# Start-up of the first layer: order of input loads, block turns and splits, and lower-bound arithmetic around the first projection products

A Trainium2 kernel in Tile, reviewed for correctness before it was run.

## The reference

~~~python
import math
import jax, jax.numpy as jnp
from jax import lax
import numpy as np
D_MODEL = 1024
BATCH = 1
SEQ = 1024
DEPTH = 2
N_A_LAYERS = DEPTH // 2
N_B_LAYERS = DEPTH - N_A_LAYERS
HG_HEADS = 8
HG_DIM = D_MODEL // HG_HEADS
HG_CHUNK = 32
SW_Q_HEADS = 16
SW_KV_HEADS = 4
SW_HEAD_DIM = D_MODEL // SW_Q_HEADS
SW_GROUP = SW_Q_HEADS // SW_KV_HEADS
SW_WINDOW = 128
REL_BUCKETS = 32
REL_MAX_DIST = 128
FFN_DIM = 2816
CONV_WIDTH = 3
ALPHA = (2.0 * DEPTH) ** 0.25
BETA = (8.0 * DEPTH) ** -0.25
LN_EPS = 1e-5
RMS_EPS = 1e-6
kernel_name = "yoco_hgrn2_swa_sink_convffn"
def layer_norm(x, g, b):
    xf = x.astype(jnp.float32)
    mu = xf.mean(-1, keepdims=True)
    var = jnp.square(xf - mu).mean(-1, keepdims=True)
    y = (xf - mu) * lax.rsqrt(var + LN_EPS) * g.astype(jnp.float32) + b.astype(jnp.float32)
    return y.astype(x.dtype)
def hgrn2_chunkwise(q, k, v, log_f):
    B, S, H, Dk = q.shape
    Dv = v.shape[-1]
    n = S // HG_CHUNK
    def chunks(a):
        return a.reshape(B, n, HG_CHUNK, H, a.shape[-1]).transpose(1, 0, 3, 2, 4)
    qc, kc, vc = chunks(q), chunks(k), chunks(v)
    bc = jnp.cumsum(chunks(log_f), axis=3)
    causal = jnp.tril(jnp.ones((HG_CHUNK, HG_CHUNK), dtype=bool))[:, :, None]
    def step(state, inp):
        q_, k_, v_, b_ = inp
        o_inter = jnp.einsum('bhtk,bhkv->bhtv', q_ * jnp.exp(b_), state)
        diff = b_[:, :, :, None, :] - b_[:, :, None, :, :]
        decay = jnp.where(causal, jnp.exp(jnp.minimum(diff, 0.0)), 0.0)
        scores = jnp.einsum('bhtsk,bhsk->bhts', q_[:, :, :, None, :] * decay, k_)
        o = o_inter + jnp.einsum('bhts,bhsv->bhtv', scores, v_)
        b_last = b_[:, :, -1, :]
        k_dec = k_ * jnp.exp(b_last[:, :, None, :] - b_)
        state = jnp.exp(b_last)[..., None] * state + jnp.einsum('bhsk,bhsv->bhkv', k_dec, v_)
        return state, o
    state0 = jnp.zeros((B, H, Dk, Dv), jnp.float32)
    _, o = lax.scan(step, state0, (qc, kc, vc, bc))
    return o.transpose(1, 0, 3, 2, 4).reshape(B, S, H, Dv)
def hgrn2_mixer(h, w_in, lower_bound, g_norm_w, w_out):
    B, S, D = h.shape
    q, f, i, g = jnp.split(h @ w_in, 4, axis=-1)
    def heads(a):
        return a.reshape(B, S, HG_HEADS, HG_DIM).astype(jnp.float32)
    lb = lower_bound.astype(jnp.float32).reshape(HG_HEADS, HG_DIM)
    fg = lb + (1.0 - lb) * jax.nn.sigmoid(heads(f))
    o = hgrn2_chunkwise(jax.nn.silu(heads(q)), 1.0 - fg, heads(i), jnp.log(fg))
    o = o * lax.rsqrt(jnp.mean(jnp.square(o), -1, keepdims=True) + RMS_EPS)
    o = o * g_norm_w.astype(jnp.float32) * jax.nn.silu(heads(g))
    return o.reshape(B, S, D).astype(h.dtype) @ w_out
def t5_causal_bucket(dist):
    exact = REL_BUCKETS // 2
    d = jnp.maximum(dist, 1).astype(jnp.float32)
    log_b = exact + (jnp.log(d / exact) / math.log(REL_MAX_DIST / exact)
                     * (REL_BUCKETS - exact)).astype(jnp.int32)
    return jnp.where(dist < exact, dist, jnp.minimum(log_b, REL_BUCKETS - 1))
def banded_bias_and_mask(rel_table, n_blocks):
    t = jnp.arange(SW_WINDOW)[:, None] + SW_WINDOW
    s = jnp.arange(2 * SW_WINDOW)[None, :]
    dist = t - s
    bias = rel_table[t5_causal_bucket(jnp.maximum(dist, 0))].transpose(2, 0, 1)
    band = (dist >= 0) & (dist < SW_WINDOW)
    has_prev = (jnp.arange(n_blocks) > 0)[:, None, None]
    mask = band[None] & (has_prev | (s >= SW_WINDOW)[None])
    return bias, mask
def swa_sink_mixer(h, k, v, w_q, sinks, bias, mask, w_out):
    B, S, D = h.shape
    nb = S // SW_WINDOW
    q = (h @ w_q).reshape(B, nb, SW_WINDOW, SW_KV_HEADS, SW_GROUP, SW_HEAD_DIM)
    def with_prev(a):
        ab = a.reshape(B, nb, SW_WINDOW, SW_KV_HEADS, SW_HEAD_DIM)
        prev = jnp.pad(ab, ((0, 0), (1, 0), (0, 0), (0, 0), (0, 0)))[:, :-1]
        return jnp.concatenate([prev, ab], axis=2)
    kk, vv = with_prev(k), with_prev(v)
    scale = SW_HEAD_DIM ** -0.5
    logits = jnp.einsum('bntgrd,bnsgd->bngrts', q, kk).astype(jnp.float32) * scale
    logits = logits + bias.astype(jnp.float32).reshape(SW_KV_HEADS, SW_GROUP, SW_WINDOW, 2 * SW_WINDOW)
    logits = jnp.where(mask[None, :, None, None], logits, -jnp.inf)
    sink = sinks.astype(jnp.float32).reshape(1, 1, SW_KV_HEADS, SW_GROUP, 1)
    m = jnp.maximum(logits.max(-1), sink)
    p = jnp.exp(logits - m[..., None])
    denom = p.sum(-1) + jnp.exp(sink - m)
    o = jnp.einsum('bngrts,bnsgd->bntgrd', p, vv.astype(jnp.float32))
    o = o / jnp.moveaxis(denom, -1, 2)[..., None]
    return o.reshape(B, S, D).astype(h.dtype) @ w_out
def conv_ffn(h, w_in, conv_w, conv_b, w_out):
    u = h @ w_in
    C = u.shape[-1]
    u = lax.conv_general_dilated(u, conv_w[:, None, :], window_strides=(1,),
                                 padding=[(CONV_WIDTH - 1, 0)],
                                 dimension_numbers=('NWC', 'WIO', 'NWC'),
                                 feature_group_count=C) + conv_b
    a, b = jnp.split(u, 2, axis=-1)
    return (jax.nn.silu(a) * b) @ w_out
def setup_inputs(seed: int = 0) -> dict:
    key = jax.random.key(seed)
    ks = jax.random.split(key, 24)
    D, F = D_MODEL, FFN_DIM
    kv_dim = SW_KV_HEADS * SW_HEAD_DIM
    nrm = jax.random.normal
    x = nrm(ks[0], (BATCH, SEQ, D), jnp.float32)
    hgrn_w_in = nrm(ks[1], (N_A_LAYERS, D, 4 * D), jnp.float32) * D ** -0.5
    hgrn_w_in = hgrn_w_in.at[..., 2 * D:3 * D].multiply(BETA)
    hgrn_lb_logits = nrm(ks[2], (N_A_LAYERS + 1, D), jnp.float32) * 0.5
    hgrn_gnorm_w = 1.0 + 0.02 * nrm(ks[3], (N_A_LAYERS, HG_DIM), jnp.float32)
    hgrn_w_out = nrm(ks[4], (N_A_LAYERS, D, D), jnp.float32) * D ** -0.5 * BETA
    swa_w_q = nrm(ks[5], (N_B_LAYERS, D, D), jnp.float32) * D ** -0.5
    swa_sinks = nrm(ks[6], (N_B_LAYERS, SW_Q_HEADS), jnp.float32) * 0.5
    swa_w_out = nrm(ks[7], (N_B_LAYERS, D, D), jnp.float32) * D ** -0.5 * BETA
    shared_w_kv = nrm(ks[8], (D, 2 * kv_dim), jnp.float32) * D ** -0.5
    shared_w_kv = shared_w_kv.at[:, kv_dim:].multiply(BETA)
    rel_bias = nrm(ks[9], (REL_BUCKETS, SW_Q_HEADS), jnp.float32) * 0.5
    ffn_w_in = nrm(ks[10], (DEPTH, D, 2 * F), jnp.float32) * D ** -0.5 * BETA
    ffn_conv_w = nrm(ks[11], (DEPTH, CONV_WIDTH, 2 * F), jnp.float32) * CONV_WIDTH ** -0.5
    ffn_conv_b = nrm(ks[12], (DEPTH, 2 * F), jnp.float32) * 0.02
    ffn_w_out = nrm(ks[13], (DEPTH, F, D), jnp.float32) * F ** -0.5 * BETA
    ln_mix_g = 1.0 + 0.02 * nrm(ks[14], (DEPTH, D), jnp.float32)
    ln_mix_b = 0.02 * nrm(ks[15], (DEPTH, D), jnp.float32)
    ln_ffn_g = 1.0 + 0.02 * nrm(ks[16], (DEPTH, D), jnp.float32)
    ln_ffn_b = 0.02 * nrm(ks[17], (DEPTH, D), jnp.float32)
    return {"x": x, "hgrn_w_in": hgrn_w_in, "hgrn_lb_logits": hgrn_lb_logits,
            "hgrn_gnorm_w": hgrn_gnorm_w, "hgrn_w_out": hgrn_w_out,
            "swa_w_q": swa_w_q, "swa_sinks": swa_sinks, "swa_w_out": swa_w_out,
            "shared_w_kv": shared_w_kv, "rel_bias": rel_bias,
            "ffn_w_in": ffn_w_in, "ffn_conv_w": ffn_conv_w, "ffn_conv_b": ffn_conv_b,
            "ffn_w_out": ffn_w_out, "ln_mix_g": ln_mix_g, "ln_mix_b": ln_mix_b,
            "ln_ffn_g": ln_ffn_g, "ln_ffn_b": ln_ffn_b}
def reference(x, hgrn_w_in, hgrn_lb_logits, hgrn_gnorm_w, hgrn_w_out,
              swa_w_q, swa_sinks, swa_w_out, shared_w_kv, rel_bias,
              ffn_w_in, ffn_conv_w, ffn_conv_b, ffn_w_out,
              ln_mix_g, ln_mix_b, ln_ffn_g, ln_ffn_b):
    B, S, D = x.shape
    n_blocks = S // SW_WINDOW
    lower_bounds = jnp.cumsum(jax.nn.softmax(hgrn_lb_logits.astype(jnp.float32), axis=0), axis=0)
    bias, mask = banded_bias_and_mask(rel_bias, n_blocks)
    h = x
    k_shared = v_shared = None
    for layer in range(DEPTH):
        if layer < N_A_LAYERS:
            mix = hgrn2_mixer(h, hgrn_w_in[layer], lower_bounds[layer],
                              hgrn_gnorm_w[layer], hgrn_w_out[layer])
        else:
            j = layer - N_A_LAYERS
            mix = swa_sink_mixer(h, k_shared, v_shared, swa_w_q[j], swa_sinks[j],
                                 bias, mask, swa_w_out[j])
        h = layer_norm(ALPHA * h + mix, ln_mix_g[layer], ln_mix_b[layer])
        ff = conv_ffn(h, ffn_w_in[layer], ffn_conv_w[layer], ffn_conv_b[layer], ffn_w_out[layer])
        h = layer_norm(ALPHA * h + ff, ln_ffn_g[layer], ln_ffn_b[layer])
        if layer == N_A_LAYERS - 1:
            k_flat, v_flat = jnp.split(h @ shared_w_kv, 2, axis=-1)
            k_shared = k_flat.reshape(B, S, SW_KV_HEADS, SW_HEAD_DIM)
            v_shared = v_flat.reshape(B, S, SW_KV_HEADS, SW_HEAD_DIM)
    return h
_drawn_inputs = setup_inputs
def setup_inputs(seed=0):
    import zlib
    import numpy as np
    out = dict(_drawn_inputs(seed))
    spreads = {}
    factors = {'hgrn_lb_logits': 4.483,
     'hgrn_gnorm_w': 25.717,
     'swa_sinks': 37.944,
     'rel_bias': 4.733,
     'ffn_conv_b': 8.0}
    for name, (base, spread) in spreads.items():
        noise = np.random.default_rng([zlib.crc32(name.encode()), seed]).standard_normal(out[name].shape)
        drawn = base * np.exp(spread * noise) if base else spread * noise
        out[name] = __import__('jax').numpy.asarray(drawn.astype(out[name].dtype))
    for name, factor in factors.items():
        out[name] = (out[name] * factor).astype(out[name].dtype)
    return out
~~~

## The kernel before

This version passed the check below.

Parts that the change does not touch are left out, as marked.

~~~python
from contextlib import ExitStack, nullcontext
import numpy as np
import concourse.bass as bass
import concourse.tile as tile
from concourse import mybir
from concourse._compat import with_exitstack
from concourse.masks import make_identity
F32 = mybir.dt.float32
F32R = mybir.dt.float32r
U8 = mybir.dt.uint8
AF = mybir.ActivationFunctionType
ALU = mybir.AluOpType
P = 128
S = 1024
D = 1024
NB = S // P
KC = D // P
BL = 32
NH = 8
FF = 2816
NF = FF // P
ALPHA = float(4.0 ** 0.25)
LN_EPS = 1e-5
RMS_EPS = 1e-6
FAR = 3.0e38
BUCKETS = (list(range(16)) + [16] * 3 + [17] * 2 + [18] * 3 + [19] * 3 + [20] * 4 + [21] * 4
# ... lines 27 to 45 left out
class Order:
# ... lines 47 to 53 left out
    def behind(self, us, least):
        return max(self.v - self.t + us, least)
    def spawn(self, gen, delay=0.0):
        task = [self.t + delay, gen]
        self.chains.append(task)
# ... lines 59 to 66 left out
    def later(self, delay, make):
        def one():
            make()
            yield 0.0
        return self.spawn(one(), delay)
    def tick(self):
        for task in sorted(self.chains, key=lambda k: k[0]):
            if task[0] <= self.t:
                self.step(task)
        while self.fill and self.v < self.t + 1.5 and self.fill():
            pass
    def finish(self, tasks):
        for task in tasks:
            while task[1] is not None:
                self.step(task)
@with_exitstack
def trunk(ctx: ExitStack, tc: tile.TileContext, a: dict, out: bass.AP):
    nc = tc.nc
    PS = bass.MemoryType.PSUM
    od = Order()
    EN = mybir.EngineType
    cp = ctx.enter_context(tc.tile_pool(name="cp", bufs=1))
    sm = ctx.enter_context(tc.tile_pool(name="sm", bufs=2))
    sp = ctx.enter_context(tc.tile_pool(name="sp", bufs=1))
    mmp = ctx.enter_context(tc.tile_pool(name="mmp", bufs=4, space=PS))
    axp = ctx.enter_context(tc.tile_pool(name="axp", bufs=2, space=PS))
    drp = ctx.enter_context(tc.tile_pool(name="drp", bufs=1, space=bass.MemoryType.DRAM))
    ident = cp.tile([P, P], F32, name="ident")
    nhalf = cp.tile([P, 1], F32, name="nhalf")
    par = cp.tile([P, 17], F32, name="par")
    cwt = cp.tile([P, 2, 4, 2 * NF], F32, name="cwt")
    lbt = cp.tile([P, 2, NH], F32, name="lbt")
    msk = cp.tile([P, 7 * BL + P], U8, name="msk")
    edge = cp.tile([P, 120], F32, name="edge")
    T = cp.tile([P, 2, KC, S], F32R, name="T")
    Y = cp.tile([P, 8, D], F32, name="Y")
    HL = cp.tile([P, 12, 1024], F32R, name="HL")
    rim = sp.tile([P, 32], F32, name="rim")
    h2d = drp.tile([P, 8, D], F32, name="h2d")
    ynd = drp.tile([P, 8, D], F32, name="ynd")
    gd = drp.tile([P, NF, S], F32, name="gd")
    rbd = drp.tile([16, 2 * P], F32, name="rbd")
    gd1 = drp.tile([2, D], F32, name="gd1")
    nc.gpsimd.dma_start(gd1, a["ln_mix_g"])
    bsd = [drp.tile([P, FF // 256, 2, D], F32, name=f"bsd{l}") for l in range(2)]
    def psmm():
        return mmp.tile([P, 512], F32, name="psmm")
    def psax():
        return axp.tile([P, 1024], F32, name="psax")
# ... lines 116 to 119 left out
    def raw_tail(pool):
        tail["raw"] = [pool.tile([P, 1024], F32, name=f"raw{i}") for i in range(3)]
# ... lines 122 to 177 left out
    def ln_half(tb, i):
        if tb not in half_stats:
            half_stats[tb] = sm.tile([P, 2, 6], F32, name="st", bufs=8)
        nc.vector.bn_stats(half_stats[tb][:, i, :], Y[:, tb, i * 512:(i + 1) * 512])
    def ln_stats(tb):
        st = half_stats.pop(tb)
        mv = sm.tile([P, 2], F32, name="mv")
        rs = sm.tile([P, 1], F32, name="rs")
        nc.vector.bn_aggr(mv, st)
        nc.vector.tensor_scalar(rs, mv[:, 1:2], 1.0, LN_EPS, op0=ALU.mult, op1=ALU.add)
        nc.gpsimd.tensor_tensor(rs, rs, nhalf, op=ALU.pow)
        return mv, rs
    def ln_affine(tb, rows, dst, n=1):
# ... lines 191 to 196 left out
        for hs in parts:
            nc.vector.scalar_tensor_tensor(y[:, hs], y[:, hs], rs, rows[1][:, hs], op0=ALU.mult, op1=ALU.add)
            nc.sync.dma_start(dst(hs), y[:, hs])
    def turn_block(tb):
        ps = psax()
        for kc in range(KC):
# ... lines 203 to 217 left out
    def ln_mid(tb):
        yield 11.0 if tb < 4 else 22.0
        turn_block(tb)
    def row_tiles(tiles, g, b):
        for r, v in zip(tiles, (g, b)):
# ... lines 223 to 244 left out
    def out_proj(us, begun, rows, resid, ff, ln):
# ... lines 246 to 250 left out
        for dh in range(2):
# ... lines 252 to 254 left out
            for tb in range(NB):
# ... lines 256 to 270 left out
                if dh == 1:
                    tasks.append(od.spawn(ln(tb)))
                    od.tick()
        return tasks
# ... lines 275 to 279 left out
    class Up:
        def __init__(self, l, pool, rx):
            self.l, self.rx = l, rx
            self.wv = a["ffn_w_in"][l].rearrange("(kc p) c -> p kc c", p=P)
            self.TX = pool.tile([P, 3, 2, 4, 512], F32R, name="TX")
# ... lines 285 to 353 left out
        def product(self, p, fc, ps):
            TX = self.TX
# ... lines 356 to 400 left out
        def run(self, ready, down):
            od.finish(ready[:4])
            tiles = [psax(), psax()]
            ax = [tiles[i % 2][:, i // 2 * 512:(i // 2 + 1) * 512] for i in range(4)]
            for (p, fc), ps in zip([(p, fc) for p in (4, 5) for fc in range(2)], ax):
                self.product(p, fc, ps)
            od.finish(ready[4:])
            mm = [psmm() for _ in range(4)]
            self.pairs = [mm, ax]
# ... lines 410 to 421 left out
            for fc in range(2, NF):
                if fc > 2:
                    self.weights(fc)
                for p in (1, 2, 6, 7, 4, 5, 3):
                    self.collect(p, fc, self.product(p, fc, banks[n % 8]))
                    n += 1
                    if fc == NF - 1 and p in (1, 6, 4):
                        down.ahead.append(down.operands(0, len(down.ahead)))
    class Down:
        H = NF // 2
        ORDER = [1, 2, 5, 6, 7, 3, 4]
        def __init__(self, l, raw):
            self.last = l == 1
            self.w, self.sums, self.tasks, self.ahead = a["ffn_w_out"][l], bsd[l], [], []
            self.raw = list(raw)
        def begin(self, pool, banks):
            self.banks = banks
            self.R = pool.tile([P, 2, self.H, 512], F32, name="R")
            n = len(self.ahead) % 3
            self.raw = self.raw[:3 - n] + [pool.tile([P, 1024], F32, name="rd")] + self.raw[3 - n:]
        def block_a(self, dst, k, ar, ac):
# ... lines 443 to 449 left out
        def operands(self, i, k):
            p = self.ORDER[i]
            R = self.R[:, :, k, :] if i > 1 else None
# ... lines 453 to 494 left out
        def evacuate(self, p, tb, ps, ln):
# ... lines 496 to 506 left out
            if p in (3, 4):
                task = ln(tb if p == 3 else tb + 4, self)
                if task is not None:
                    self.tasks.append(od.spawn(task))
        def product(self, i, ln):
            p, H = self.ORDER[i], self.H
            banks = self.banks[i % 2]
            hls, late = dict(enumerate(self.ahead)) if i == 0 else {}, H - (4 if p == 4 or self.last and p == 3 else 5)
            if self.last and p == 4:
                late = 0
            held = []
            steps = [(k, tb) for k in range(late) for tb in range(4)]
            for k, tb in steps + [(k, tb) for tb in range(4) for k in range(late, H)]:
                if k not in hls:
                    hls[k] = self.operands(i, k)
                hl = hls[k]
                mm3(banks[tb], lambda j: hl[:, j, 0, tb * P:(tb + 1) * P], lambda j: hl[:, j, 1, :],
                    k == 0, k == H - 1)
                od.tick()
                if k == H - 1:
                    if i < 2:
                        self.later.append(lambda p=p, tb=tb: self.evacuate(p, tb, banks[tb], ln))
                    elif p == 6 or self.last and p == 3:
                        held.append(tb)
                        if tb > 1:
                            self.evacuate(p, held.pop(0), banks[tb - 2], ln)
                    else:
                        self.evacuate(p, tb, banks[tb], ln)
                yield
            for tb in held:
                self.evacuate(p, tb, banks[tb], ln)
        def run(self, end_rows, ln):
            self.later = []
            residual = dict(zip(range(2, 40, 5), (0, 4, 1, 5, 2, 6, 3, 7)))
            for i in range(7):
                for n, _ in enumerate(self.product(i, ln)):
                    tb = residual.get(44 * i + n)
                    if tb is not None:
                        nc.sync.dma_start(Y[:, tb, :], ynd[:, tb, :])
                    if n % 4 == 3 and (i == 0 and n > 36 or i == 1 and n < 20 or i > 1) and self.later:
                        self.later.pop(0)()
                    if i == 5 and n == 20 and end_rows is not None:
                        row_tiles([self.free_rows(j) for j in range(2)], *end_rows)
            return self.tasks
        def free_rows(self, j):
            return self.R[:, 0, 2 * j:2 * j + 2, :].rearrange("p a n -> p (a n)")
    x = a["x"][0]
    w_in = a["hgrn_w_in"][0]
    w_iv = w_in.rearrange("(p kc) c -> p kc c", p=P)
    hgrn_pool = tc.tile_pool(name="hp", bufs=1, reuse_waits="tile")
    with tc.tile_pool(name="t", bufs=1, reuse_waits="tile") as raws, hgrn_pool as hp:
        raw_tail(raws)
        def ig_load(h, u):
            return load(lambda r: [(r.rearrange("p (k g c) -> p k g c", k=4, g=2)[:, :, g, :],
                                    w_iv[:, 4 * u:4 * u + 4, (2 + g) * D + h * P:(2 + g) * D + (h + 1) * P])
                                   for g in range(2)])
        def ig_split(raw, eng=None):
            return split_raw(raw, eng).rearrange("p h (k c) -> p h k c", k=4)
        def qf_load(h, g):
            c0 = g * D + h * P
            return load(lambda r: [(r.rearrange("p (k c) -> p k c", k=KC), w_iv[:, :, c0:c0 + P])])
        def qf_split(raw, eng=None):
            return split_raw(raw, eng).rearrange("p h (k c) -> p h k c", k=KC)
        VG = {-1: hp.tile([P, NB, 2, P], F32, name="VG", bufs=2)}
        values_in, soon, gated = [-1], [], {}
        def values(h, tb, ps):
            vg = VG[h][:, tb]
            nc.scalar.copy(vg, ps[:, 256:].rearrange("p (g c) -> p g c", g=2))
            yield 0.9
            nc.vector.tensor_tensor(vg, vg, ps[:, :256].rearrange("p (g c) -> p g c", g=2), op=ALU.add)
            od.vec(0.45)
            if tb == NB - 1:
                values_in[0] = h
            if tb % 2:
                G = VG[h][:, tb - 1:tb + 1, 1, :]
                sg = hp.tile([P, 2, P], F32, name="sg")
                yield 0.7
                nc.scalar.activation(sg, G, AF.Sigmoid)
                yield 0.8
                nc.vector.tensor_tensor(G, G, sg, op=ALU.mult)
                od.vec(0.4)
        def first_values(ps):
            pv = ps.rearrange("p (t g c) -> p t g c", t=2, g=2)
            vg = VG[0][:, :2]
            nc.scalar.activation(vg[:, :, 1, :], pv[:, :, 1, :], AF.Sigmoid)
            nc.scalar.copy(vg[:, :, 0, :], pv[:, :, 0, :])
            yield 1.4
            nc.vector.tensor_tensor(vg[:, :, 1, :], vg[:, :, 1, :], pv[:, :, 1, :], op=ALU.mult)
            od.vec(0.4)
        def ig_block(h, us, tp, ahead=None):
            if tp == 0:
                VG[h] = hp.tile([P, NB, 2, P], F32, name="VG", bufs=2)
            if ahead:
                ps = psmm()
                first_rows(us, ps, ahead)
                soon.append(od.spawn(first_values(ps)))
                gated[h] = soon[-1:]
            for tb in () if ahead else (2 * tp, 2 * tp + 1):
                ps, ts = psmm(), slice(tb * P, (tb + 1) * P)
                for kc in range(KC):
                    w = us[kc // 4]
                    nc.tensor.matmul(ps, T[:, 0, kc, ts], w[:, :, kc % 4, :], start=kc == 0, stop=False)
                    nc.tensor.matmul(ps[:, :256], T[:, 1, kc, ts], w[:, 0, kc % 4, :], start=False, stop=kc == KC - 1)
                    od.t += 0.347
                    od.tick()
                soon.append(od.spawn(values(h, tb, ps)))
                gated.setdefault(h, []).append(soon[-1])
                od.tick()
        def soon_all(left=0):
            while len(soon) > left:
                od.finish([soon.pop(0)])
        def ig_first(raw):
            hl = hl_at(ring["hl"] % 6)
            ring["hl"] += 1
            by_gate = lambda t: t.rearrange("p (k g c) -> p k g c", k=4, g=2)
            for g in range(2):
                nc.vector.tensor_copy(by_gate(hl[:, 0])[:, :, g, :], by_gate(raw)[:, :, g, :])
            low_part(hl[:, 1], raw, hl[:, 0], nc.gpsimd)
            return hl.rearrange("p h (k c) -> p h k c", k=4)
        def ig_second(raw):
            hl = hl_at(ring["hl"] % 6)
            ring["hl"] += 1
            for k in range(2):
                nc.scalar.copy(hl[:, 0, 512 * k:512 * (k + 1)], raw[:, 512 * k:512 * (k + 1)])
            low_part(hl[:, 1], raw, hl[:, 0], None)
            return hl.rearrange("p h (k c) -> p h k c", k=4)
        def first_rows(us, ps, ahead):
            for i in range(2):
                passes = [(0, 0, 0), (1, 0, 0), (0, 0, 1), (1, 0, 1), (0, 1, 0), (0, 1, 1)] if i == 0 else [
                    (0, 0, 0), (0, 0, 1), (0, 1, 0), (0, 1, 1), (1, 0, 0), (1, 0, 1)]
                for n, (x, w, u) in enumerate(passes):
                    for k in range(4):
                        nc.tensor.matmul(ps[:, i * 256:(i + 1) * 256], T[:, x, 4 * u + k, i * P:(i + 1) * P], us[u][:, w, k, :],
                                         start=n + k == 0, stop=n == 5 and k == 3)
                        od.t += 256 / 2365.0
                    if i == 0 and n == 3 or i == 1 and n in (1, 3):
                        next(ahead, None)
                    od.tick()
        still = Y[:, 7, :P]
        nc.vector.memset(still, 0.0)
        make_identity(nc, ident)
        nc.gpsimd.memset(nhalf, -0.5)
        one = hp.tile([P, P], F32, name="one")
        nc.gpsimd.memset(one, 1.0)
        A = hp.tile([P, NB, P], F32, name="A")
        nc.gpsimd.memset(A, 0.0)
        Ab = hp.tile([P, NB, BL], F32, name="Ab")
        nc.gpsimd.memset(Ab, 0.0)
        with tc.tile_pool(name="ep", bufs=1, reuse_waits="tile") as ep:
            pr = ep.tile([17, P], F32, name="pr")
            def x_load(tb):
                nc.sync.dma_start(Y[:, tb, :], x[tb * P:(tb + 1) * P, :])
            def x_quarters(tb, n):
                quarters(Y[:, tb:tb + n, :].rearrange("p n d -> p (n d)"), x[tb * P:(tb + n) * P, :])
            def x_turn(tb):
                turn_squares(Y[:, tb, :], Y[:, tb - 3, :])
            def x_split(tb):
                split_turned(tb, Y[:, tb - 3, :])
            def x_block(tb):
                ts = slice(tb * P, (tb + 1) * P)
                halves = [psmm() for _ in range(2)]
                for k in range(KC):
                    tr(halves[k // 4][:, k % 4 * P:(k % 4 + 1) * P], Y[:, tb, k::KC])
                for i, ps in enumerate(halves):
                    ks = slice(4 * i, 4 * i + 4)
                    split(T[:, 0, ks, ts], T[:, 1, ks, ts], ps.rearrange("p (k t) -> p k t", k=4))
            def x_pair(tb):
                for t in (tb, tb + 1):
                    yield 0.0
                    x_turn(t)
                    x_split(t)
                    yield 2.0
            warm = sm.tile([P, 1], F32, name="warm")
            mf = hp.tile([P, 7 * BL + P], F32, name="kd")
            nc.gpsimd.dma_start(pr[:16, :], a["hgrn_lb_logits"].rearrange("r (k p) -> (r k) p", p=P))
            nc.gpsimd.dma_start(pr[16:17, :], a["hgrn_gnorm_w"])
            with tc.manual_schedule(engines={EN.PE, EN.SP, EN.Activation, EN.DVE}):
                nc.scalar.activation(warm, nhalf, AF.Exp)
                x_load(0)
                raw0 = ig_load(0, 0)
                raw1 = ig_load(0, 1)
                for tb in range(1, 3):
                    x_load(tb)
                x_quarters(3, 1)
                us = [ig_first(raw0)]
                lm = ep.tile([P, NH], F32, name="lm")
                le = ep.tile([P, 2, NH], F32, name="le")
                idle = psmm()
                for n in (9, 3):
                    for _ in range(n):
                        nc.tensor.matmul(idle[:, :P], still, still, start=True, stop=True)
                    if n == 9:
                        x_block(0)
                us.append(ig_second(raw1))
                def x_first():
                    x_block(1)
                    yield 1.0
                    x_turn(3)
                    turn_block(2)
                    yield 1.2
                    x_split(3)
                def lower_bounds():
                    yield 0.0
                    ps = psmm()
                    nc.tensor.transpose(ps[:, :17], pr, ident[:17, :17])
                    nc.vector.tensor_copy(par, ps[:, :17])
                    nc.vector.tensor_tensor(lm, par[:, 0:8], par[:, 8:16], op=ALU.max)
                    for r in range(2):
                        nc.vector.tensor_tensor(le[:, r, :], par[:, 8 * r:8 * r + 8], lm, op=ALU.subtract)
                    nc.scalar.activation(le, le, AF.Exp)
                    nc.scalar.activation(warm, nhalf, AF.Sigmoid)
                    nc.vector.tensor_tensor(lm, le[:, 0, :], le[:, 1, :], op=ALU.add)
                    nc.vector.reciprocal(lm, lm)
                    nc.vector.tensor_tensor(lbt[:, 0, :], le[:, 0, :], lm, op=ALU.mult)
                    nc.vector.tensor_scalar(lbt[:, 1, :], lbt[:, 0, :], -1.0, 1.0, op0=ALU.mult, op1=ALU.add)
                bounds = od.spawn(lower_bounds(), 4.9)
                ahead = x_first()
                ig_block(0, us, 0, ahead=ahead)
                od.finish([od.spawn(ahead), bounds])
                x_quarters(4, 2)
                raws0 = {"f": qf_load(0, 1)}
                x_quarters(6, 2)
                raws0["q"] = qf_load(0, 0)
                nc.sync.dma_start(mf, a["masks"])
                w0 = {}
                for tp in range(1, NB // 2 - 1):
                    ahead = od.spawn(x_pair(2 * tp + 2), 0.5)
                    ig_block(0, us, tp)
                    od.finish([ahead])
                    soon_all(1)
                w0["f"] = qf_split(raws0["f"])
                ig_block(0, us, NB // 2 - 1)
                w0["q"] = qf_split(raws0["q"])
                soon_all()
                nc.vector.tensor_copy(msk, mf)
        def conv_params():
            yield 330.0
            for l in range(2):
                crs = []
                for k in range(2):
                    crs.append(hp.tile([88, P], F32, name="cr", bufs=2))
                    for j in range(2):
                        q = 2 * k + j
                        src = a["ffn_conv_w"][l, q] if q < 3 else a["ffn_conv_b"][l]
                        nc.scalar.dma_start(crs[k][44 * j:44 * (j + 1), :], src.rearrange("(c p) -> c p", p=P))
                yield 10.0
                for k, cr in enumerate(crs):
                    ps = psmm()
                    nc.tensor.transpose(ps[:, :88], cr, ident[:88, :88])
                    nc.vector.tensor_copy(cwt[:, l, 2 * k:2 * k + 2, :],
                                          ps[:, :88].rearrange("p (a b) -> p a b", a=2))
                    yield 3.0
            rb = hp.tile([32, 16], F32, name="rb")
            nc.scalar.dma_start(rb, a["rel_bias"])
            oh = hp.tile([32, 2 * P], F32, name="oh")
            nc.scalar.dma_start(oh, a["onehot"])
            yield 10.0
            ps = psmm()
            nc.tensor.matmul(ps[:16, :2 * P], rb, oh, start=True, stop=True)
            rl = hp.tile([16, 2 * P], F32, name="rl")
            nc.vector.tensor_scalar(rl, ps[:16, :2 * P], -1.0, None, op0=ALU.mult)
            yield 3.0
            nc.scalar.dma_start(rbd, rl)
        params = od.spawn(conv_params())
        def qf(h, weights):
            qs = hp.tile([P, S], F32, name="qs")
            fg = hp.tile([P, S], F32, name="fg")
            kp = hp.tile([P, S], F32, name="kp", bufs=2)
            for half in range(2):
                ts = slice(half * 512, (half + 1) * 512)
                ps = psmm()
                proj_T(weights["f"], half, ps)
                nc.scalar.activation(fg[:, ts], ps, AF.Sigmoid)
                nc.scalar.activation(fg[:, ts], fg[:, ts], AF.Identity, bias=lbt[:, 0, h:h + 1],
                                     scale=lbt[:, 1, h:h + 1])
                nc.scalar.activation(kp[:, ts], fg[:, ts], AF.Identity, bias=one[:, 0:1], scale=-1.0)
                yield
                ps = psmm()
                proj_T(weights["q"], half, ps)
                nc.scalar.activation(qs[:, ts], ps, AF.Sigmoid)
                def query(ts=ts, ps=ps):
                    nc.vector.tensor_tensor(qs[:, ts], qs[:, ts], ps, op=ALU.mult)
                    od.vec(0.7)
                if half == 0:
                    soon.append(od.later(1.2, query))
                else:
                    query()
                yield
            weights["out"] = qs, fg, kp
        def recur(h, qs, fg, kp):
            qp = hp.tile([P, S], F32, name="qp")
            tot = hp.tile([P, S], F32, name="tot")
            def column_sums(ps, r, n):
                rv = r.rearrange("p (c b t) -> p c b t", b=P // BL, t=n)
                for b in range(P // BL):
                    mm32(ps[b * BL:(b + 1) * BL], one[:, :BL], rv[:, :, b, :], cost=ps.shape[1] / 2400.0,
                         tile_position=(0, b * BL))
            def place(dst, mi, src, view=lambda t: t):
                mask = view(msk[:, mi * BL:(mi + 1) * BL])
                nc.vector.copy_predicated(dst, mask.unsqueeze(1).to_broadcast(list(dst.shape)), src)
                od.vec(0.4)
            def second(v, m):
                return v.rearrange("p c (b u m) -> p c b u m", u=2, m=m)[:, :, :, 1, :]
            def scores(i, pv, K, Q):
                m = 1 << i
                qv = Q.rearrange("p (c s) -> p c s", s=BL)
                pv = pv.rearrange("p c (b m) -> p c b m", m=m)
                for c in range(NB):
                    for b in range(P // BL):
                        o, g = b * BL, c * (P // BL) + b
                        mm32(pv[o:o + BL, c], K[:, g * BL:(g + 1) * BL], second(qv, m)[:, g], cost=0.03,
                             tile_position=(0, o))
                def put():
                    mask = msk[:, (2 + i) * BL:(3 + i) * BL].rearrange("p (b u m) -> p b u m", u=2, m=m)[:, :, 1, :]
                    dst = second(Ab, m)
                    nc.vector.copy_predicated(dst, mask.unsqueeze(1).to_broadcast(list(dst.shape)), pv)
                    od.vec(0.3)
                return put
            def blocks(i, pv, K, Q):
                m = 1 << i
                for c in range(NB):
                    for b in range(P // (2 * m)):
                        t = 2 * m * b + m
                        for o in range(2 * m * b, 2 * m * b + m, BL):
                            mm32(pv[o:o + BL, c, t:t + m], K[:, c * P + o:c * P + o + BL],
                                 Q[:, c * P + t:c * P + t + m], cost=0.03 * m / BL, tile_position=(0, o))
                def put():
                    for b in range(P // (2 * m)):
                        o = 2 * m * b
                        nc.scalar.copy(A[o:o + m, :, o + m:o + 2 * m], pv[o:o + m, :, o + m:o + 2 * m])
                return put
            def stash(i, t):
                halves = lambda v: v.rearrange("p (b u m) -> p b u m", u=2, m=1 << i)
                nc.scalar.copy(halves(t)[:, :, 1, :], halves(qp)[:, :, 1, :])
                nc.scalar.copy(halves(t)[:, :, 0, :], halves(kp)[:, :, 0, :])
                return t
            level = [fg, 0]
            def update(i):
                m = 1 << i
                nb = S // (2 * m)
                Tm, off = level
                qv = qp.rearrange("p (b u m) -> p b u m", u=2, m=m)
                kv = kp.rearrange("p (b u m) -> p b u m", u=2, m=m)
                tv = Tm[:, off:off + 2 * nb].rearrange("p (b u) -> p b u", u=2)
                nc.vector.tensor_tensor(qv[:, :, 1, :], qv[:, :, 1, :],
                                        tv[:, :, 0:1].to_broadcast([P, nb, m]), op=ALU.mult)
                nc.vector.tensor_tensor(kv[:, :, 0, :], kv[:, :, 0, :],
                                        tv[:, :, 1:2].to_broadcast([P, nb, m]), op=ALU.mult)
                noff = 0 if i == 0 else off + 2 * nb
                nc.vector.tensor_tensor(tot[:, noff:noff + nb], tv[:, :, 0], tv[:, :, 1], op=ALU.mult)
                level[:] = tot, noff
                od.vec(1.3 + nb / 700.0)
            yield 0.0
            r0 = hp.tile([P, S], F32, name="St")
            nc.vector.tensor_tensor(r0, qs, kp, op=ALU.mult)
            nc.vector.tensor_tensor(qp, qs, fg, op=ALU.mult)
            od.vec(4.4)
            idle = VG[h - 1].rearrange("p c g d -> p (c g d)")
            r1 = idle[:, S:S + S // 2]
            nc.vector.tensor_tensor(r1, kp[:, 0::2], qp[:, 1::2], op=ALU.mult)
            update(0)
            r2 = hp.tile([P, 2, S // 4, 2], F32, name="kd")
            for j in range(2):
                nc.vector.tensor_tensor(r2[:, j], kp[:, j::4].unsqueeze(2).to_broadcast([P, S // 4, 2]),
                                        qp.rearrange("p (b u) -> p b u", u=4)[:, :, 2:], op=ALU.mult)
            yield od.behind(-1.0, 5.0)
            update(1)
            early = stash(2, idle[:, :S])
            yield od.behind(0.0, 0.5)
            update(2)
            yield od.behind(0.6, 2.1)
            ps = psax()
            chunks = lambda t: t.rearrange("p (c t) -> p c t", c=NB)
            sums0, sums1, sums2 = ps[:, :256], ps[:, 256:384], ps[:, 512:768]
            column_sums(sums0, r0, 32)
            column_sums(sums1, r1, 16)
            column_sums(sums2, r2.rearrange("p j b u -> p (j b u)"), 16)
            puts = [scores(2, chunks(ps[:, 384:512]), early, early), scores(3, chunks(ps[:, 768:896]), kp, qp)]
            update(3)
            early = stash(4, hp.tile([P, S], F32, name="kd"))
# ... lines 887 to 900 left out
            early = stash(6, hp.tile([P, S], F32, name="kd"))
# ... lines 902 to 916 left out
            kd = hp.tile([P, S], F32, name="kd")
# ... lines 918 to 921 left out
            V, G = VG[h][:, :, 0, :], VG[h][:, :, 1, :]
# ... lines 923 to 926 left out
            St = hp.tile([P, NB, P], F32, name="St")
# ... lines 928 to 937 left out
            for c in range(NB):
                cs = slice(c * P, (c + 1) * P)
                mm32(ps[:, cs], A[:, c, :], V[:, c, :], stop=c == 0)
                if c:
                    mm32(ps[:, cs], qp[:, cs], St[:, c, :], start=False)
            od.finish(gated[h])
            og = hp.tile([P, NB, P], F32, name="og")
            pv = ps.rearrange("p (c t) -> p c t", c=NB)
            nc.vector.tensor_tensor(og, pv, G, op=ALU.mult)
            od.vec(1.2)
            values_done[0] = h
            normed.append(od.spawn(norm(h, pv, og)))
        def norm(h, pv, og):
            ss = sm.tile([P, NB], F32, name="ss")
            junk = hp.tile([P, P], F32, name="sq")
# ... lines 953 to 956 left out
            nc.gpsimd.tensor_scalar(ss, ss, 1.0 / P, RMS_EPS, op0=ALU.mult, op1=ALU.add)
            nc.gpsimd.tensor_tensor(ss, ss, nhalf.to_broadcast([P, NB]), op=ALU.pow)
            yield 5.4
            nc.vector.tensor_tensor(og, og, ss.unsqueeze(2).to_broadcast([P, NB, P]), op=ALU.mult)
# ... lines 961 to 1002 left out
        def rest():
            while lowparts:
                lay_low()
            od.finish(old)
            soon[:] = [t for t in soon if t[1] is not None]
            old[:] = soon
# ... lines 1009 to 1045 left out
        with tc.manual_schedule(engines={EN.PE, EN.SP, EN.Activation, EN.DVE, EN.Pool}):
# ... lines 1047 to 1058 left out
            def all_heads():
                h = -1
                while h < NH - 1:
# ... lines 1062 to 1064 left out
                    yield from recur(h, *args)
            task = od.spawn(all_heads())
            w = nw
            for h in range(1, NH):
# ... lines 1069 to 1086 left out
                for tp in range(NB // 2):
# ... lines 1088 to 1090 left out
                    if h == NH - 1 and tp:
                        moved.append(od.spawn(moves(tp - 1), 0.8))
                        if tp == 1:
                            rest()
# ... lines 1095 to 1104 left out
            soon_all()
            od.finish([params] + moved[:2])
            moved.append(od.spawn(moves(NB // 2 - 1), 3.0))
            us = out_us
            begun = []
# ... lines 1110 to 1125 left out
            while values_done[0] < NH - 1:
                od.step(task)
            od.finish(moved)
            while movelows:
                lay_moved()
            od.fill = None
            ps = psax()
            for tb in range(4, 6):
                begun.append(ps[:, (tb - 4) * 512:(tb - 3) * 512])
                out_part(begun[tb], us, tb, range(KC - 1))
            od.finish(normed)
    def ffn(l, begun, us, rows, resid, end_rows, ln):
        with tc.tile_pool(name=f"t{l}", bufs=1, reuse_waits="tile") as pool:
            tail["R"] = pool.tile([P, 3, 1024], F32R, name="HT")
            tail["raw"] = [pool.tile([P, 1024], F32, name=f"rx{i}") for i in range(3)]
            down = Down(l, tail["raw"])
            with tc.tile_pool(name=f"u{l}", bufs=1, reuse_waits="tile") as pu:
# ... lines 1143 to 1145 left out
            with tc.tile_pool(name=f"d{l}", bufs=1, reuse_waits="tile") as pd:
# ... lines 1147 to 1153 left out
    with (tc.tile_pool(name="ta", bufs=1, reuse_waits="tile") as raws,
          tc.tile_pool(name="at", bufs=1, reuse_waits="tile") as at):
        raw_tail(raws)
        Kh = at.tile([P, 2, 2, S], F32R, name="Kh")
        tri = at.tile([P, 2, P], F32, name="tri")
        nc.scalar.dma_start(tri, a["tri"])
        sinks = at.tile([P, P], F32, name="sk")
# ... lines 1161 to 1164 left out
        Kl = at.tile([P, 2, S], F32R, name="Kl")
        Vt = at.tile([P, NB, 256], F32, name="Vt")
# ... lines 1167 to 1192 left out
        W0 = at.tile([P, 2, 4, P], F32, name="W0")
        bfs = {}
        def bias_load(c):
            pp, r = divmod(c, 4)
            bfs[c] = at.tile([P, 2, P], F32, name="bf", bufs=3)
# ... lines 1198 to 1207 left out
        def q_proj(hl):
            qs, done = [], []
            yield qs, done
            for half in range(2):
                q = at.tile([P, 2, 512], F32R, name="q", bufs=3)
# ... lines 1213 to 1230 left out
        class Step:
# ... lines 1232 to 1246 left out
            def take(self):
                Xs = at.tile([P, 2, 2, P + 32], F32, name="X", bufs=4)
# ... lines 1249 to 1263 left out
            def exps(self):
                nm = sm.tile([P, 2, 2], F32, name="nm")
                self.dn = sm.tile([P, 2, 2], F32, name="dn")
                nc.vector.tensor_reduce(nm, self.Xs, axis=mybir.AxisListType.X, op=ALU.min)
                for e in range(2):
                    for jj in range(2):
                        nc.scalar.activation(self.Xs[:, e, jj, :], self.Xs[:, e, jj, :], AF.Exp, bias=nm[:, e, jj:jj + 1],
                                             scale=-1.0, accum_out=self.dn[:, e, jj:jj + 1])
            def shares(self):
# ... lines 1273 to 1316 left out
        with tc.manual_schedule(engines={EN.PE, EN.Activation, EN.DVE, EN.Pool}):
            od.finish(lns[:4])
            k_part(0)
            hl = q_unit(0)
# ... lines 1321 to 1325 left out
            for _ in range(4):
                next(g)
            od.finish(lns[4:6])
            v_part(2)
            while done:
                q_split(*done.pop(0))
            od.finish(lns[6:])
            k_part(1)
            hl = q_unit(1)
# ... lines 1335 to 1339 left out
            nc.scalar.activation(sm.tile([P, 1], F32, name="warm"), nhalf, AF.Exp)
# ... lines 1341 to 1420 left out
_INS = ["x", "hgrn_w_in", "hgrn_lb_logits", "hgrn_gnorm_w", "hgrn_w_out", "swa_w_q", "swa_sinks", "swa_w_out",
        "shared_w_kv", "rel_bias", "ffn_w_in", "ffn_conv_w", "ffn_conv_b", "ffn_w_out",
        "ln_mix_g", "ln_mix_b", "ln_ffn_g", "ln_ffn_b"]
def build(arrays):
    import concourse.bacc as bacc
    nc = bacc.Bacc("TRN2", target_bir_lowering=False, num_devices=1, dynamic_dma_scratch_size=1024)
    aps = {n: nc.dram_tensor(f"in_{n}_dram", v.shape, mybir.dt.from_np(v.dtype), kind="ExternalInput").ap()
           for n, v in arrays.items()}
    out = nc.dram_tensor("out_0_dram", (1, S, D), F32, kind="ExternalOutput").ap()
# ... lines 1430 to 1440 left out
~~~

## The change

The change pipelines the turning of the input blocks by one: each step splits the block turned in the previous step, then turns the next one, so the split no longer follows directly on its own turn. To support this, blocks 4 and 5 are loaded earlier and block 4 is turned during the first rows of products. The lower-bound computation is cut into a logits part, an exponential and a closing part. These are placed at fixed points of the look-ahead generator instead of running as a separately timed task.

~~~diff
--- before.py
+++ after.py
@@ -671,11 +671,11 @@
                     ks = slice(4 * i, 4 * i + 4)
                     split(T[:, 0, ks, ts], T[:, 1, ks, ts], ps.rearrange("p (k t) -> p k t", k=4))
             def x_pair(tb):
                 for t in (tb, tb + 1):
-                    yield 0.0
-                    x_turn(t)
                     x_split(t)
+                    if t < NB - 1:
+                        x_turn(t + 1)
                     yield 2.0
             warm = sm.tile([P, 1], F32, name="warm")
             mf = hp.tile([P, 7 * BL + P], F32, name="kd")
             nc.gpsimd.dma_start(pr[:16, :], a["hgrn_lb_logits"].rearrange("r (k p) -> (r k) p", p=P))
@@ -687,8 +687,9 @@
                 raw1 = ig_load(0, 1)
                 for tb in range(1, 3):
                     x_load(tb)
                 x_quarters(3, 1)
+                x_quarters(4, 2)
                 us = [ig_first(raw0)]
                 lm = ep.tile([P, NH], F32, name="lm")
                 le = ep.tile([P, 2, NH], F32, name="le")
                 idle = psmm()
@@ -697,34 +698,35 @@
                         nc.tensor.matmul(idle[:, :P], still, still, start=True, stop=True)
                     if n == 9:
                         x_block(0)
                 us.append(ig_second(raw1))
-                def x_first():
-                    x_block(1)
-                    yield 1.0
-                    x_turn(3)
-                    turn_block(2)
-                    yield 1.2
-                    x_split(3)
-                def lower_bounds():
-                    yield 0.0
+                def lower_logits():
                     ps = psmm()
                     nc.tensor.transpose(ps[:, :17], pr, ident[:17, :17])
                     nc.vector.tensor_copy(par, ps[:, :17])
                     nc.vector.tensor_tensor(lm, par[:, 0:8], par[:, 8:16], op=ALU.max)
                     for r in range(2):
                         nc.vector.tensor_tensor(le[:, r, :], par[:, 8 * r:8 * r + 8], lm, op=ALU.subtract)
-                    nc.scalar.activation(le, le, AF.Exp)
-                    nc.scalar.activation(warm, nhalf, AF.Sigmoid)
+                def lower_bounds():
                     nc.vector.tensor_tensor(lm, le[:, 0, :], le[:, 1, :], op=ALU.add)
                     nc.vector.reciprocal(lm, lm)
                     nc.vector.tensor_tensor(lbt[:, 0, :], le[:, 0, :], lm, op=ALU.mult)
                     nc.vector.tensor_scalar(lbt[:, 1, :], lbt[:, 0, :], -1.0, 1.0, op0=ALU.mult, op1=ALU.add)
-                bounds = od.spawn(lower_bounds(), 4.9)
+                def x_first():
+                    x_block(1)
+                    x_turn(3)
+                    lower_logits()
+                    yield 1.0
+                    turn_block(2)
+                    nc.scalar.activation(le, le, AF.Exp)
+                    x_split(3)
+                    nc.scalar.activation(warm, nhalf, AF.Sigmoid)
+                    yield 1.2
+                    x_turn(4)
+                    lower_bounds()
                 ahead = x_first()
                 ig_block(0, us, 0, ahead=ahead)
-                od.finish([od.spawn(ahead), bounds])
-                x_quarters(4, 2)
+                od.finish([od.spawn(ahead)])
                 raws0 = {"f": qf_load(0, 1)}
                 x_quarters(6, 2)
                 raws0["q"] = qf_load(0, 0)
                 nc.sync.dma_start(mf, a["masks"])
~~~

## The check

The check is the build for the chip, then a run in the instruction-level simulator with its race detector on. The run must end, and the outputs must be finite and agree with the reference within bounds. The ways it can end:

A. it passes
B. a data race: two accesses to the same memory (SBUF, PSUM or DRAM) that nothing orders, a PSUM bank conflict among them
C. a semaphore race: a wait that different increments can meet, or an increment or clear that is not ordered with a wait and can change what the wait sees
D. deadlock or hang: instructions wait on each other for ever, whether the build finds the cycle, the simulator stops, or the run times out
E. NaN or inf turns up in an output or on the way
F. wrong values: finite, but they differ from the reference by more than the check allows
G. a read of memory that was never written or still holds another tile's data, or an access out of bounds
H. the build refuses the kernel: no space, an operand or instruction that the hardware rules do not allow, or a check of the builder such as low-precision accumulation
I. the chip stops the program with an error

## The review, before the run

The main risk is `Y`, which holds both the loaded blocks and the turned scratch. `x_turn(t)` reads `Y[:, t]` and writes `Y[:, t-3]`; `x_split(t)` reads `Y[:, t-3]`. Each overwritten block must already have been consumed, in emission order.

- `x_turn(3)` overwrites block 0, read by `x_block(0)` before `ig_block` starts.
- `x_turn(4)` overwrites block 1, read by `x_block(1)` at the first `next(ahead, None)`. The turn comes at the third.
- `x_turn(5)` overwrites block 2, read by `turn_block(2)` at the second `next`.
- `x_turn(6)` overwrites block 3, whose reader is `x_turn(3)`.
- `x_turn(7)` overwrites block 4, whose reader is `x_turn(4)`.
- Inside one trip, `x_split(t)` reads `Y[:, t-3]` while `x_turn(t + 1)` touches `t-2` and `t+1`. These are disjoint.

**Loads before reads.** `x_turn(4)` now runs inside `first_rows`. `x_quarters(4, 2)` has moved above `ig_first`, so its DMA is emitted first. `x_turn(6)` is now reached in the first `x_pair`, with `tb` = 4. `x_quarters(6, 2)` is still emitted before that loop, so the earlier turn does not read unwritten bytes. That load also overwrites `still`, but the idle matmuls precede it and Tile tracks the overlap.

**Coverage of T.** Blocks 0 and 1 come from `x_block`, 2 from `turn_block`, and 3 from `x_split(3)` in `x_first`. Blocks 4 and 5 come from the first pair, 6 and 7 from the second. `if t < NB - 1` stops a turn of block 8. Every block is turned once and split once. `od.finish([ahead])` closes each pair before the `ig_block` that reads it: pair 4 and 5 runs with `tp` = 1 and is read at `tp` = 2; pair 6 and 7 is read at `tp` = 3.

**Generator counts.** `first_rows` calls `next` three times: (i=0, n=3), (i=1, n=1) and (i=1, n=3). `x_first` still has two yields, so the third call runs `x_turn(4)` and `lower_bounds()` and exhausts it. The later `od.finish([od.spawn(ahead)])` meets an exhausted generator, as in the old version. `x_block(1)` is still emitted before the i=1 products read T columns 128 to 255.

**Lower bounds.** DVE writes `le`, ACT applies Exp in place, and DVE then sums it in `lower_bounds`. The calls stand in that order and the operands are tracked tiles. `lbt` is complete before `qf` reads it. No visible use of the removed `bounds` remains. Moving Exp and Sigmoid around `x_split(3)` changes only ACT order.

**PSUM slots.** `psmm` has four. `idle`, the two halves of `x_block(0)` and the `first_rows` accumulator take them. `x_block(1)` takes two more and the logits transpose a third, reusing the slots of `idle` and the two halves. The readers of those halves were emitted earlier and do not depend on the new transpose. The accumulator keeps its bank, so the logits transpose cannot clear its written-bits. `turn_block` uses `psax`, which has two slots and a separate pool.

**Deadlock.** PE, SP, ACT and DVE are issued in trace order, and every wait points back to an earlier instruction. PE may stall on the `pr` DMA and DVE on block 3 or 4, but neither DMA depends on a stalled instruction. Four more early SP DMAs go to fresh `Y` bytes.

**Numerics.** The arithmetic and operands are the same; only the order changes.

The place deserving the least trust is the early `x_turn(4)` with its moved load, together with the omitted bodies of `turn_squares` and `split_turned`. Hidden scratch shared between them would be exposed by turning one block ahead. Their visible arguments are only `Y` slices and the block index, and Tile would still order shared tiles.

Chances: A 93%, B 1%, C 1%, D 2%, E 0.5%, F 1%, G 1%, H 0.5%, I 0%.

Forecast: A.

## The result

The version passed the check. It also gave the right result on a Trainium2 chip.

## An earlier try

An earlier version of this change read memory that it had not written, or went out of bounds:

~~~text
RuntimeError: Attempt to read data for sbuf tensor Y_82 (id: 13) accessed memory that's uninitialized
~~~

From that version to this one:

~~~diff
--- before.py
+++ after.py
@@ -682,18 +682,19 @@
             nc.gpsimd.dma_start(pr[16:17, :], a["hgrn_gnorm_w"])
             with tc.manual_schedule(engines={EN.PE, EN.SP, EN.Activation, EN.DVE}):
                 nc.scalar.activation(warm, nhalf, AF.Exp)
                 x_load(0)
                 raw0 = ig_load(0, 0)
                 raw1 = ig_load(0, 1)
                 for tb in range(1, 3):
                     x_load(tb)
                 x_quarters(3, 1)
+                x_quarters(4, 2)
                 us = [ig_first(raw0)]
                 lm = ep.tile([P, NH], F32, name="lm")
                 le = ep.tile([P, 2, NH], F32, name="le")
                 idle = psmm()
                 for n in (9, 3):
                     for _ in range(n):
                         nc.tensor.matmul(idle[:, :P], still, still, start=True, stop=True)
                     if n == 9:
                         x_block(0)
@@ -719,19 +720,18 @@
                     nc.scalar.activation(le, le, AF.Exp)
                     x_split(3)
                     nc.scalar.activation(warm, nhalf, AF.Sigmoid)
                     yield 1.2
                     x_turn(4)
                     lower_bounds()
                 ahead = x_first()
                 ig_block(0, us, 0, ahead=ahead)
                 od.finish([od.spawn(ahead)])
-                x_quarters(4, 2)
                 raws0 = {"f": qf_load(0, 1)}
                 x_quarters(6, 2)
                 raws0["q"] = qf_load(0, 0)
                 nc.sync.dma_start(mf, a["masks"])
                 w0 = {}
                 for tp in range(1, NB // 2 - 1):
                     ahead = od.spawn(x_pair(2 * tp + 2), 0.5)
                     ig_block(0, us, tp)
                     od.finish([ahead])
~~~

## Which parts matter

Each of these was run through the same check:

- the change without its part at lines 675 to 678 (from `yield 0.0`) of the kernel before: passed the check
- the change without its part at lines 691 to 691 (from `us = [ig_first(raw0)]`) of the kernel before: read memory that it had not written, or went out of bounds ("RuntimeError: Attempt to read data for sbuf tensor Y_82 (id: 13) accessed memory that's uninitialized")

## Why

Four places in the start-up carried the risk: the load of blocks 4 and 5, the scratch reuse in `Y`, the pipelining of `x_pair`, and the split lower-bound arithmetic.

**Load before turn.** `first_rows` calls `next(ahead, None)` three times: at `i == 0`, `n == 3`, and at `i == 1` with `n` equal to 1 and 3. `x_first` has two yields. The third call therefore runs `x_turn(4)`, which reads `Y[:, 4]`, while the code is still inside `ig_block(0, us, 0, ahead=ahead)`. In the passing version `x_quarters(4, 2)` stands before `us = [ig_first(raw0)]`, so the write is issued first and the turn is made to wait for it.

The earlier try had the same `x_turn(4)` but left `x_quarters(4, 2)` after `od.finish([od.spawn(ahead)])`. The read then came first in code order, with no earlier write to wait for. A later load can only be held behind that read. The simulator stopped with "Attempt to read data for sbuf tensor Y_82 (id: 13) accessed memory that's uninitialized". Only the position of that one call differs between the two versions.

The run without the part at line 691 gave the same message. The old call after `od.finish` belongs to another hunk. If its deletion stayed in that run, blocks 4 and 5 were not loaded at all.

**Scratch in `Y`.** `x_turn(t)` reads `Y[:, t]` and writes `Y[:, t-3]`. The turn of block 4 overwrites block 1, which `x_block(1)` read at the first `next`. The turn of block 5 overwrites block 2, after `turn_block(2)`. Blocks 3 and 4 are overwritten by the turns of 6 and 7, after their own turns. A turned result waits in its own column until its split: block 4's lies in `Y[:, 1]`, which no later turn writes.

**`x_pair`.** The loop has `tp` = 1 and 2, so the pairs start at 4 and 6. The first pair splits 4, turns 5, splits 5, turns 6. The second splits 6, turns 7, splits 7, and `if t < NB - 1` stops a turn of a ninth block. `x_quarters(6, 2)` precedes the loop, so the turn of 6 finds its data.

The run with the old `x_pair` also passed. There block 4 is turned a second time, from an intact `Y[:, 4]` into the same `Y[:, 1]`. The new order inside `x_pair` is therefore not what makes the values right. Keeping the new `x_pair` while dropping `x_turn(4)` from `x_first` would leave `x_split(4)` reading block 1's original data, a likely wrong-value fault (not run).

**Lower bounds.** `lower_logits()` writes `le` at the first `next`, `nc.scalar.activation(le, le, AF.Exp)` follows at the second, and `lower_bounds()` reads `le` at the third. Calling the sums before the exponential would give wrong bounds, finite wherever the two logits of a pair differ (not run).

**Not settled.** The bodies of `turn_squares`, `split_turned` and `quarters` are left out, so their PSUM use and DMA counts cannot be checked by reading. The passing run covers them only as a whole. No run shows whether the reordering saves time.

## On a chip

The result states that this version also gave the right values on a Trainium2 chip, so correctness on that run is not left open. Whether the earlier loads shorten the start-up is shown by nothing here. The new early turn depends on a DMA having landed, and the Trainium skill's page "DMA: Bandwidth & Descriptors" says that only the full semaphore count shows this.

## The review in hindsight

The forecast was right. The deciding step was: "`x_turn(4)` now runs inside `first_rows`. `x_quarters(4, 2)` has moved above `ig_first`, so its DMA is emitted first." The earlier try failed at exactly this point, and the review also named "the early `x_turn(4)` with its moved load" as the place deserving the least trust. The count of three `next` calls against two yields supports that step.

Two statements went further than the printed code. The PSUM paragraph counts two tiles for `x_block(1)` and then "the logits transpose a third", yet `x_turn(3)` stands between them and the body of `turn_squares` is left out, so that slot count could not be confirmed from the printed code. "Four more early SP DMAs" gives a number that the omitted body of `quarters` does not show. Neither bore on the outcome.

## What to carry to other kernels

When a consumer is moved earlier, for instance into a look-ahead generator, find the exact `next` call that runs it and check that the load it needs stands before that point in code order. Dependency tracking orders a read only behind writes already issued; a load issued later does not feed it, as the earlier try showed. When a loop is pipelined by one step so that each trip prepares the next item, check the first item, here prepared outside the loop, and the last, here stopped by a guard.
